# A change to a kernel

A Trainium2 kernel in Tile for eight cores. Each change is traced through the code before it is run; then its result is given, and at the end why.

## The inputs

From the reference program:

~~~python
D_MODEL = 1024
BATCH = 1
SEQ = 256
DEPTH = 2
GRID_W = 64
CTX_LEN = 256
N_MIXERS = 2
N_POOL_LAYERS = (DEPTH + 1) // 2
N_DELTA_LAYERS = DEPTH // 2
NORM_EPS = 1e-6
POOL_WINDOWS = (2, 4, 8, 16)
N_POOL_GROUPS = 4
POOL_GROUP = D_MODEL // N_POOL_GROUPS
DN_HEADS = 8
DN_HEAD_DIM = D_MODEL // DN_HEADS
DN_CONV = 5
DN_CHUNK = 64
PEER_HEADS = 8
PEER_KEY_DIM = 256
PEER_N_KEYS = 128
PEER_N_EXPERTS = PEER_N_KEYS ** 2
PEER_TOPK = 16
PEER_BLOCK = 128
kernel_name = "hybrid_pool_deltanet_peer_dit"
_drawn_inputs = setup_float32
def setup_float32(seed: int = 0) -> dict:
    key = jax.random.key(0)
    ks = jax.random.split(key, 24)
    D = D_MODEL
    f32 = jnp.float32
    nrm = lambda k, shape, s: jax.random.normal(k, shape, f32) * s
    dt = jnp.exp(jax.random.uniform(ks[13], (N_DELTA_LAYERS, 2, DN_HEADS), f32,
                                    minval=float(np.log(1e-3)), maxval=float(np.log(1e-1))))
    return {
        "x": nrm(ks[0], (BATCH, SEQ, D), 1.0),
        "c": nrm(ks[1], (BATCH, D), 1.0),
        "ctx": nrm(ks[2], (BATCH, CTX_LEN, D), 1.0),
        "c_ctx": nrm(ks[3], (D,), 1.0),
        "mod_w": nrm(ks[4], (DEPTH, D, 6 * D), 0.5 * D ** -0.5),
        "mod_b": nrm(ks[5], (DEPTH, 6 * D), 0.02),
        "norm1_g": 1.0 + nrm(ks[6], (DEPTH, D), 0.02),
        "norm2_g": 1.0 + nrm(ks[7], (DEPTH, D), 0.02),
        "pool_w": nrm(ks[8], (N_POOL_LAYERS, N_POOL_GROUPS, POOL_GROUP, POOL_GROUP), POOL_GROUP ** -0.5),
        "pool_scale": 1.0 + nrm(ks[9], (N_POOL_LAYERS, D), 0.1),
        "dn_w_in": nrm(ks[10], (N_DELTA_LAYERS, D, 4 * D + 4 * DN_HEADS), D ** -0.5),
        "dn_conv_w": nrm(ks[11], (N_DELTA_LAYERS, DN_CONV, 3 * D), DN_CONV ** -0.5),
        "dn_a_log": jnp.log(jax.random.uniform(ks[12], (N_DELTA_LAYERS, 2, DN_HEADS), f32, minval=1.0, maxval=16.0)),
        "dn_dt_bias": dt + jnp.log(-jnp.expm1(-dt)),
        "dn_norm_g": 1.0 + nrm(ks[14], (N_DELTA_LAYERS, DN_HEAD_DIM), 0.02),
        "dn_w_out": nrm(ks[15], (N_DELTA_LAYERS, D, D), D ** -0.5),
        "peer_wq": nrm(ks[16], (DEPTH, D, PEER_HEADS * PEER_KEY_DIM), D ** -0.5),
        "peer_keys": nrm(ks[17], (DEPTH, PEER_HEADS, 2, PEER_N_KEYS, PEER_KEY_DIM // 2), (PEER_KEY_DIM // 2) ** -0.5),
        "peer_u": nrm(ks[18], (DEPTH, PEER_N_EXPERTS, D), D ** -0.5),
        "peer_v": nrm(ks[19], (DEPTH, PEER_N_EXPERTS, D), 0.5),
        "final_g": 1.0 + nrm(ks[20], (D,), 0.02),
    }
def setup_float32(seed=0):
    import zlib
    import numpy as np
    out = dict(_drawn_inputs(seed))
    spreads = {}
    factors = {'ctx': 3.055,
     'c_ctx': 4.378,
     'norm1_g': 4.146,
     'norm2_g': 3.287,
     'dn_norm_g': 8.0,
     'final_g': 2.952}
    for name, (base, spread) in spreads.items():
        noise = np.random.default_rng([zlib.crc32(name.encode()), seed]).standard_normal(out[name].shape)
        drawn = base * np.exp(spread * noise) if base else spread * noise
        out[name] = __import__('jax').numpy.asarray(drawn.astype(out[name].dtype))
    for name, factor in factors.items():
        out[name] = (out[name] * factor).astype(out[name].dtype)
    return out
def setup_inputs():
    return {k: jnp.asarray(v).astype(jnp.bfloat16) for k, v in setup_float32(0).items()}
~~~

## The kernel

This version passes the check below. Parts that the changes do not touch are left out, as marked.

~~~python
import numpy as np
import ml_dtypes
import concourse.bass as bass
from concourse import mybir
BF = mybir.dt.bfloat16
F32 = mybir.dt.float32
U32 = mybir.dt.uint32
ACT = mybir.ActivationFunctionType
ALU = mybir.AluOpType
AX = mybir.AxisListType
GROUPS = [list(range(8))]
EPS = 1e-6
NEG = -1.0e30
DBG = None
GA = 4
def input_shard_spec():
    allc = ("core_a", "core_b", "hbm")
    return {
        "mod_w": (None, None, allc),
        "mod_b": (None, allc),
        "peer_wq": (None, None, allc),
        "peer_keys": (None, allc, None, None, None),
        "peer_u": (None, allc, None),
        "peer_v": (None, allc, None),
    }
def _pool_mats():
    out = np.zeros((4, 2, 256, 256), np.float64)
    for wi, w in enumerate((2, 4, 8, 16)):
        def box(n):
            m = np.zeros((n, n))
            for t in range(n):
                lo, hi = max(t - w // 2, 0), min(t - w // 2 + w, n)
                m[t, lo:hi] = 1.0 / (hi - lo)
            return m
        out[wi, 0] = np.kron(box(4), box(64)) - np.eye(256)
        out[wi, 1] = box(256) - np.eye(256)
    t = out.transpose(0, 1, 3, 2).reshape(4, 2, 2, 128, 256)
    return np.ascontiguousarray(t.transpose(3, 0, 1, 2, 4)).reshape(128, -1).astype(ml_dtypes.bfloat16)
SLOTS = [(0, 1, 16, 0), (1, 1, 8, 16), (2, 2, 5, 24), (4, 4, 3, 34), (8, 8, 1, 46)]
NSLOT = 54
def _consts_bf():
    i = np.arange(128)
    ident = np.eye(128)
    iota = np.tile(i[None], (128, 1))
# ... lines 45 to 57 left out
def _consts_f():
    i = np.arange(128)
    ident = np.eye(128)
    tri_f = (i[:, None] <= i[None]).astype(np.float64)
    tri_b = (i[:, None] >= i[None]).astype(np.float64)
    ones = np.ones((128, 128))
    return np.ascontiguousarray(np.concatenate([ident, tri_f, tri_b, ones], 1)).astype(np.float32)
def _bc(ap, dim, n):
    shape = list(ap.shape)
    v = ap.unsqueeze(dim)
    shape.insert(dim, n)
    return v.to_broadcast(shape)
def kernel(tc, ins, outs):
    nc = tc.nc
    out = outs[0]
    pid = nc.partition_id()
    def dbg(name, ap):
        if DBG is not None:
            DBG(name, ap)
    from contextlib import ExitStack
    es = ExitStack()
    const = es.enter_context(tc.sbuf_pool(name="const", bufs=1))
    wp = es.enter_context(tc.sbuf_pool(name="weights", bufs=1))
    pers = es.enter_context(tc.sbuf_pool(name="pers", bufs=1))
    work = es.enter_context(tc.sbuf_pool(name="work", bufs=2))
    ps = es.enter_context(tc.psum_pool(name="ps", bufs=4))
    accp = es.enter_context(tc.psum_pool(name="accp", bufs=1))
    def psum(name="ps"):
        return ps.tile([128, 512], F32, name=name, tag="ps")
    def psum_bf(name="psb"):
        return ps.tile([128, 1024], BF, name=name, tag="ps")
    cin = const.tile([16, 128], BF, name="cin")
    nc.sync.dma_start(out=cin[0:8, :], in_=ins["c"][0, :].rearrange("(k p) -> k p", p=128))
    nc.scalar.dma_start(out=cin[8:16, :], in_=ins["c_ctx"][:].rearrange("(k p) -> k p", p=128))
    cb_np = _consts_bf()
    cbd = nc.inline_tensor(cb_np, name="cbf")
    cb = const.tile([128, 400], BF, name="cb")
    nc.scalar.dma_start(out=cb[:], in_=cbd[:, 0:400])
    identb, iotab, onesb, sel = cb[:, 0:128], cb[:, 128:256], cb[:, 256:384], cb[:, 384:400]
    modwt = wp.tile([128, 16384], BF, name="modwt", tag="vt")
    modws = modwt[:, 0:12288].rearrange("p (l k c) -> p l k c", l=2, k=8)
    for k in range(2):
        nc.sync.dma_start(out=modws[:, 0, 4 * k:4 * k + 4], in_=ins["mod_w"][0, 512 * k:512 * k + 512].rearrange("(k p) c -> p k c", p=128))
    modb = const.tile([12, 128], BF, name="modb")
    nc.sync.dma_start(out=modb[:], in_=ins["mod_b"][:, :].rearrange("l (j c) -> (l j) c", c=128))
    xin = pers.tile([128, 4, 1024], BF, name="xin", tag="slP0")
    xs = pers.tile([128, 4, 1024], BF, name="xs", tag="slP1")
    xT = pers.tile([128, 8, 512], BF, name="xT", tag="slQ0")
    pT = pers.tile([128, 8, 512], BF, name="pT", tag="slQ1")
    pm = pers.tile([128, 4, 2, 2, 256], BF, name="pm", tag="slR0")
    sq = pers.tile([128, 8, 512], BF, name="sq", tag="slR1")
    nc.sync.dma_start(out=xin[:, 0:2, :], in_=ins["x"][0].rearrange("(a p) d -> p a d", p=128))
    nc.sync.dma_start(out=xin[:, 2:4, :], in_=ins["ctx"][0].rearrange("(a p) d -> p a d", p=128))
    grow = const.tile([48, 128], BF, name="grow")
    nc.sync.dma_start(out=grow[0:16, :], in_=ins["norm1_g"][:, :].rearrange("l (k p) -> (l k) p", p=128))
    nc.sync.dma_start(out=grow[16:32, :], in_=ins["norm2_g"][:, :].rearrange("l (k p) -> (l k) p", p=128))
    nc.sync.dma_start(out=grow[32:40, :], in_=ins["pool_scale"][0, :].rearrange("(k p) -> k p", p=128))
    nc.sync.dma_start(out=grow[40:48, :], in_=ins["final_g"][:].rearrange("(k p) -> k p", p=128))
    cf_np = _consts_f()
    cfd = nc.inline_tensor(cf_np, name="cff")
    cf = const.tile([128, cf_np.shape[1]], F32, name="cf")
    identf, trif, trib, onesf = [cf[:, i * 128:(i + 1) * 128] for i in range(4)]
    pm_np = _pool_mats()
    pmd = nc.inline_tensor(pm_np, name="poolm")
    nc.sync.dma_start(out=pm[:], in_=pmd[:, :].rearrange("p (w s k t) -> p w s k t", w=4, s=2, k=2))
    nc.sync.dma_start(out=cf[:, 0:128], in_=cfd[:, 0:128])
    poolw = pers.tile([128, 4, 2, 256], BF, name="poolw", tag="hT")
    wq, keysT, uT, vt, kraw, uraws = {}, {}, {}, {}, {}, {}
    def load_wq(l):
        wq[l] = wp.tile([128, 8, 256], BF, name=f"wq{l}", tag="wq")
        nc.sync.dma_start(out=wq[l][:], in_=ins["peer_wq"][l].rearrange("(k p) c -> p k c", p=128))
        kr = work.tile([128, 2, 128], BF, name="kraw", tag="kraw")
        nc.sync.dma_start(out=kr[:], in_=ins["peer_keys"][l, 0].rearrange("p k d -> k p d"))
        kraw[l] = kr
    def keys_T(l):
        kr = kraw[l]
        kp = psum_bf("kps")
        for p in range(2):
            nc.tensor.transpose(kp[:, p * 128:(p + 1) * 128], kr[:, p, :], identb)
        keysT[l] = wp.tile([128, 2, 128], F32, name=f"keysT{l}", tag="keysT")
        nc.vector.tensor_copy(keysT[l][:], kp[:, 0:256].rearrange("d (p k) -> d p k", p=2))
    def load_u(l, es_=range(16), on_act=lambda e: e % 2 == 1):
        if l not in uT:
            uT[l] = wp.tile([128, 8, 2048], BF, name=f"uT{l}", tag="uT")
        for e in es_:
            if (l, e) in uraws:
                raw = uraws[l, e]
            else:
                raw = work.tile([128, 1024], BF, name="uraw", tag="uraw", bufs=3)
                nc.sync.dma_start(out=raw[:], in_=ins["peer_u"][l, e * 128:(e + 1) * 128, :])
            tp = psum_bf("ups")
            for k in range(8):
                nc.tensor.transpose(tp[:, k * 128:(k + 1) * 128], raw[:, k * 128:(k + 1) * 128], identb)
            dst = uT[l][:, :, e * 128:(e + 1) * 128]
            src = tp[:].rearrange("d (k e) -> d k e", k=8)
            if on_act(e):
                nc.scalar.copy(dst, src)
            else:
                nc.vector.tensor_copy(dst, src)
    def load_v(l):
        vt[l] = wp.tile([128, 16, 1024], BF, name=f"vt{l}", tag="vt")
        for g in range(8):
            nc.sync.dma_start(out=vt[l][:, 2 * g:2 * g + 2, :],
                              in_=ins["peer_v"][l, g * 256:(g + 1) * 256, :].rearrange("(e p) d -> p e d", p=128))
    def silu_from(dst, src, shape, tag):
        e = work.tile(shape, F32, name="sl_e", tag="sl", bufs=1)
        nc.scalar.activation(e[:], src, ACT.Exp, scale=-1.0)
        nc.vector.tensor_scalar(e[:], e[:], 1.0, None, ALU.add)
        nc.vector.reciprocal(e[:], e[:])
        nc.vector.tensor_tensor(dst, src, e[:], ALU.mult)
    cps = psum_bf("cps")
    nc.tensor.transpose(cps[:, 0:16], cin[:], identb[0:16, 0:16])
    ccol = const.tile([128, 16], F32, name="ccol")
    nc.vector.tensor_copy(ccol[:], cps[:, 0:16])
    sc = const.tile([128, 2, 8], BF, name="sc")
    silu_from(sc[:].rearrange("p s k -> p (s k)"), ccol[:], [128, 16], "c")
    iota16 = const.tile([128, 128, 16], BF, name="iota16")
    nc.gpsimd.tensor_copy(iota16[:], _bc(iotab, 2, 16))
    modsT = [None, None]
    gcol = const.tile([128, 48], F32, name="gcol")
    bcol = const.tile([128, 12], F32, name="bcol")
# ... lines 179 to 181 left out
    def gain_cols():
        bps = psum_bf("bps")
        nc.tensor.transpose(bps[:, 0:12], modb[:], identb[0:12, 0:12])
        nc.vector.tensor_copy(bcol[:], bps[:, 0:12])
    def gate_bulk(t):
        nc.vector.tensor_copy(poolw[:, 0, 0, 0:1], t[:, 5, 0:1])
        nc.sync.dma_start(out=poolw[:], in_=ins["pool_w"][0].rearrange("g (k p) o -> p g k o", p=128))
    def mods(l):
        mp = psum("mps")
        for j in range(6):
            for k in range(8):
                nc.tensor.matmul(mp[:, 2 * j:2 * j + 2], modws[:, l, k, j * 128:(j + 1) * 128], sc[:, :, k], start=(k == 0), stop=(k == 7))
        if l == 0:
            gain_cols()
        mrow = const.tile([128, 6, 2], F32, name=f"mrow{l}")
        nc.vector.tensor_tensor(mrow[:], mp[:, 0:12].rearrange("p (j s) -> p j s", s=2), _bc(bcol[:, 6 * l:6 * l + 6], 2, 2), ALU.add)
        if l == 0:
            gate_bulk(mrow)
        mall = pers.tile([128, 8, 12], F32, name=f"mall{l}")
        with tc.collective(replica_groups=GROUPS, shared_outs=[mall[:]], sems=1) as cc:
            (rs,) = cc.sems
            inc = cc.remote_dma_broadcast_einops(mall[:], mrow[:].rearrange("p j s -> p (j s)"), remote_sem=rs, repeat="R p c -> S p R c")
            cc.wait_inc(rs, inc, acquire=[mall[:]])
        modsT[l] = mall[:].rearrange("p r c -> p (r c)").rearrange("p (m k s) -> p s m k", m=6, s=2)
    T = 512
    epsc = const.tile([128, 1], F32, name="epsc")
    nc.vector.memset(epsc[:], EPS)
    ss = const.tile([128, 4], F32, name="ss")
    def rsqrt_ms(dst, src, n):
        nc.scalar.activation(dst, src, ACT.Sqrt, scale=1.0 / n, bias=epsc[0:dst.shape[0], :])
        nc.vector.reciprocal(dst, dst)
    def affine_cols(l, which, gains):
        a = pers.tile([128, 2, 8], F32, name=f"aff{l}{which}")
        m = modsT[l]
        nc.vector.tensor_scalar(a[:], m[:, :, which + 1, :], 1.0, None, ALU.add)
        nc.vector.tensor_tensor(a[:], a[:], _bc(gains, 1, 2), ALU.mult)
        return a, m[:, :, which, :]
    def score_bias(l, b, ns):
        bb = pers.tile([128, ns, 8], BF, name=f"bb{l}")
# ... lines 221 to 226 left out
        qb = pers.tile([128, 2, 2], F32, name=f"qb{l}")
# ... lines 228 to 230 left out
        for st in range(ns):
            for p in range(2):
                nc.tensor.matmul(sbp[:, (st * 2 + p) * 128:(st * 2 + p + 1) * 128], qb[:, p, st:st + 1].to_broadcast([128, 128]),
                                 keysT[l][:, p, :], start=True, stop=True)
        sb = pers.tile([128, 2, 256], F32, name=f"sb{l}", tag="sb")
        nc.vector.tensor_copy(sb[:, 0:ns, :], sbp[:, 0:ns * 256].rearrange("t (s c) -> t s c", s=ns))
        yield sb
    def q_step(l, qps, hu_k, k):
        for p in range(2):
            nc.tensor.matmul(qps[p][:, 0:hu_k.shape[-1]], wq[l][:, k, p * 128:(p + 1) * 128], hu_k, start=(k == 0), stop=(k == 7))
    def finish_scores(l, ntile, qps, sqs, sb, rs_bc):
        n = ntile * 128
        qT = work.tile([128, 2, 512], F32, name="qT", tag="w4")
        nc.scalar.copy(qT[:, 0, 0:n], qps[0][:, 0:n])
        nc.vector.tensor_copy(qT[:, 1, 0:n], qps[1][:, 0:n])
        ssc = accp.tile([128, 512], F32, name="ssc", tag="acc10")
        for a in range(ntile):
            for k in range(8):
                nc.tensor.matmul(ssc[:, a:a + 1], sqs(k)[:, a * 128:(a + 1) * 128], onesb[:, 0:1], start=(k == 0), stop=(k == 7))
        rc = pers.tile([128, 4], F32, name=f"rc{l}")
        rsqrt_ms(rc[:, 0:ntile], ssc[:, 0:ntile], 1024)
        S = pers.tile([128, 4, 2, 128], F32, name="S", tag="S")
        for a2_ in range(ntile // 2):
            sp = psum("sp")
            for a in range(2):
                for p in range(2):
                    nc.tensor.matmul(sp[:, (a * 2 + p) * 128:(a * 2 + p + 1) * 128],
                                     qT[:, p, (2 * a2_ + a) * 128:(2 * a2_ + a + 1) * 128], keysT[l][:, p, :], start=True, stop=True)
            for a in range(2):
                t = 2 * a2_ + a
                nc.vector.scalar_tensor_tensor(S[:, t, :, :].rearrange("t p k -> t (p k)"), sp[:, a * 256:(a + 1) * 256], rc[:, t:t + 1],
                                               sb[:, a2_, :], ALU.mult, ALU.add)
        rbp = accp.tile([128, 512], F32, name="rbp", tag="acc11")
        for a in range(ntile):
            nc.tensor.matmul(rbp[:, a * 128:(a + 1) * 128], rc[:, a:a + 1].to_broadcast([128, 128]), identf, start=True, stop=True)
        nc.scalar.copy(rs_bc[:, 0:n], rbp[:, 0:n])
        dbg(f"S{l}", S[:, 0:ntile])
        return S
    man = tc.manual_schedule(engines={mybir.EngineType.PE, mybir.EngineType.DVE, mybir.EngineType.Activation})
    man.__enter__()
    mods(0)
    rstd0 = const.tile([128, 4], F32, name="rstd0")
    for a in (0, 2):
        nc.scalar.activation(xs[:, a, :], xin[:, a, :], ACT.Square, accum_out=ss[:, a:a + 1])
        nc.vector.scalar_tensor_tensor(xs[:, a + 1, :], xin[:, a + 1, :], 1.0, xin[:, a + 1, :], ALU.mult, ALU.mult,
                                       accum_out=ss[:, a + 1:a + 2])
    def x_transpose(k):
        tp = psum_bf("xtp")
        for a in range(4):
            nc.tensor.transpose(tp[:, a * 128:(a + 1) * 128], xin[:, a, k * 128:(k + 1) * 128], identb)
        if k < 4:
            nc.vector.tensor_copy(xT[:, k, :], tp[:, 0:512])
        else:
            nc.scalar.copy(xT[:, k, :], tp[:, 0:512])
    for k in range(4):
        x_transpose(k)
    rsqrt_ms(rstd0[:], ss[:], 1024)
    for a in range(4):
        nc.vector.tensor_scalar(xs[:, a, :], xin[:, a, :], rstd0[:, a:a + 1], None, ALU.mult)
    for k in range(4, 8):
        x_transpose(k)
    gcol_ps = psum_bf("gps")
    nc.tensor.transpose(gcol_ps[:, 0:48], grow[:], identb[0:48, 0:48])
    nc.vector.tensor_copy(gcol[:], gcol_ps[:, 0:48])
    def pool_mm(k):
        pp = accp.tile([128, 512], F32, name="pp", tag=f"acc{(k // 2) % 2}{k % 2}")
        for s in range(2):
            for kk in range(2):
                nc.tensor.matmul(pp[:, s * 256:(s + 1) * 256], xs[:, 2 * s + kk, k * 128:(k + 1) * 128],
                                 pm[:, k // 2, s, kk, :], start=(kk == 0), stop=(kk == 1))
        return pp
    pps = [pool_mm(k) for k in range(4)]
    load_wq(0)
    uextra = pers.tile([128, 2, 1024], BF, name="uextra", tag="S")
    for e in range(6):
        raw = modwt[:, 12288 + e * 1024:13312 + e * 1024] if e < 4 else uextra[:, e - 4]
        nc.sync.dma_start(out=raw, in_=ins["peer_u"][0, e * 128:(e + 1) * 128, :])
        uraws[0, e] = raw
    a1, _ = affine_cols(0, 0, g1[0])
    gt = pers.tile([128, 2, 8], F32, name="gt")
    nc.vector.tensor_tensor(gt[:], modsT[0][:, :, 2, :], _bc(pscale, 1, 2), ALU.mult)
    def pooled(k):
        for s in range(2):
            sl = slice(s * 256, (s + 1) * 256)
            if s == 0:
                nc.scalar.mul(pT[:, k, sl], pps[k][:, sl], a1[:, s, k:k + 1])
            else:
                nc.vector.tensor_scalar(pT[:, k, sl], pps[k][:, sl], a1[:, s, k:k + 1], None, ALU.mult)
        if k < 4:
            pps.append(pool_mm(k + 4))
    hx = pers.tile([128, 8, 512], F32, name="hx", tag="slX")
    hu = pers.tile([128, 8, 512], BF, name="hu", tag="slP0")
    def mix(o):
        yp = psum("yp")
        for kk in range(2):
            nc.tensor.matmul(yp[:], poolw[:, o // 2, kk, (o % 2) * 128:(o % 2 + 1) * 128], pT[:, 2 * (o // 2) + kk, :],
                             start=(kk == 0), stop=(kk == 1))
        for s in range(2):
            sl = slice(s * 256, (s + 1) * 256)
            nc.vector.scalar_tensor_tensor(hx[:, o, sl], yp[:, sl], gt[:, s, o:o + 1], xT[:, o, sl], ALU.mult, ALU.add)
        for s in range(2):
            sl = slice(s * 256, (s + 1) * 256)
            nc.scalar.mul(hu[:, o, sl], hx[:, o, sl], a2[:, s, o:o + 1])
        if o < 6:
            nc.gpsimd.tensor_tensor(sq[:, o, :], hx[:, o, :], hx[:, o, :], ALU.mult)
        else:
            nc.scalar.activation(sq[:, o, :], hx[:, o, :], ACT.Square)
    a2, b2 = affine_cols(0, 3, g2[0])
    sbg = score_bias(0, b2, 2)
    next(sbg)
    pooled(0)
    pooled(1)
    mix(0)
    pooled(2)
    pooled(3)
    mix(1)
    pooled(4)
    pooled(5)
    mix(2)
    pooled(6)
    pooled(7)
    qps = [accp.tile([128, 512], F32, name="qp", tag=f"acc0{p}") for p in range(2)]
    mix(3)
    keys_T(0)
    q_step(0, qps, hu[:, 0, :], 0)
    load_u(0, (0, 1), lambda e: e % 2 == 0)
    for o in range(4, 8):
        mix(o)
        q_step(0, qps, hu[:, o - 3, :], o - 3)
        if o == 4:
            next(sbg)
        elif o == 5:
            sb0 = next(sbg)
        load_u(0, ((2, 3), (4, 5), (6, 7), (8,))[o - 4], lambda e: e % 2 == 0)
    nc.vector.tensor_copy(modws[:, 1, 0, 0:1], hx[:, 7, 0:1])
    nc.sync.dma_start(out=modws[:, 1], in_=ins["mod_w"][1].rearrange("(k p) c -> p k c", p=128))
    for o in range(5, 8):
        q_step(0, qps, hu[:, o, :], o)
    dbg("hx", hx[:])
    rs_bc = pers.tile([128, 512], F32, name="rs_bc")
    S0 = finish_scores(0, 4, qps, lambda k: sq[:, k, :], sb0, rs_bc)
    hown = pers.tile([128, 8, 4, 16], F32, name="hown")
    nc.vector.tensor_copy(hown[:].rearrange("d k a p -> d (k a) p"),
                          hx[:].rearrange("d k (a r p) -> d (k a) r p", a=4, r=8)[:, :, bass.ds(pid, 1), :].rearrange("d q o p -> d q (o p)"))
    hT = pers.tile([128, 8, 512], BF, name="hT", tag="hT")
    for o in range(8):
        eng = nc.gpsimd if o % 2 else nc.vector
        eng.tensor_tensor(hx[:, o, :], hx[:, o, :], rs_bc[:], ALU.mult)
    for o in range(8):
        nc.scalar.activation(hT[:, o, 0:256], hx[:, o, 0:256], ACT.Identity, scale=a2[:, 0, o:o + 1], bias=b2[:, 0, o:o + 1])
        if o % 2 == 0:
            nc.vector.tensor_scalar(hT[:, o, 256:512], hx[:, o, 256:512], a2[:, 1, o:o + 1], b2[:, 1, o:o + 1], ALU.mult, ALU.add)
        else:
            nc.scalar.activation(hT[:, o, 256:512], hx[:, o, 256:512], ACT.Identity, scale=a2[:, 1, o:o + 1], bias=b2[:, 1, o:o + 1])
    dbg("hT", hT[:])
    man.__exit__(None, None, None)
    def route(l, u, ut, S):
        a0 = u * ut
        V = pers.tile([128, ut, 2, 16], F32, name="V", tag=f"V{u}")
        I = pers.tile([128, ut, 2, 16], U32, name="I", tag=f"I{u}")
        If = pers.tile([128, ut, 2, 16], F32, name="If", tag=f"If{u}")
        for a in range(ut):
            for p in range(2):
                s2 = work.tile([128, 128], F32, name="s2", tag="s2")
                src = S[:, a0 + a, p, :]
                nc.vector.max(V[:, a, p, 0:8], src)
                nc.vector.match_replace(s2[:], V[:, a, p, 0:8], src, NEG)
                nc.vector.max(V[:, a, p, 8:16], s2[:])
                nc.vector.max_index(I[:, a, p, 0:8], V[:, a, p, 0:8], src)
# ... lines 400 to 402 left out
        C = pers.tile([128, ut, NSLOT], F32, name="C", tag=f"C{u}")
        CD = pers.tile([128, ut, NSLOT], F32, name="CD", tag=f"CD{u}")
# ... lines 405 to 408 left out
        SC = pers.tile([128, ut, 16], F32, name="SC", tag=f"SC{u}")
        PO = pers.tile([128, ut, 16], U32, name="PO", tag=f"PO{u}")
        POf = pers.tile([128, ut, 16], F32, name="POf", tag=f"POf{u}")
        for a in range(ut):
            c2 = work.tile([128, NSLOT], F32, name="c2", tag="c2")
# ... lines 414 to 420 left out
        PK = pers.tile([128, ut, 3, 16], F32, name="PK", tag=f"PK{u}")
        nmx = work.tile([128, 4], F32, name="nmx", tag="nmx")
        zs = work.tile([128, 4], F32, name="zs", tag="zs")
# ... lines 424 to 426 left out
        code = work.tile([128, 4, 16], F32, name="code", tag="code")
        for a in range(ut):
            for k in range(16):
                junk = work.tile([128, NSLOT], BF, name="jk", tag="jk")
# ... lines 431 to 434 left out
        ci = work.tile([128, 2, 4, 16], U32, name="ci", tag="ci")
# ... lines 436 to 445 left out
        pks = pers.tile([48, 8, n], BF, name="pks", tag=f"pks{u}")
        nc.vector.tensor_copy(pks[:].rearrange("q s (a p) -> q s a p", p=16),
                              pkp[0:48, 0:ut * 128].rearrange("q (a s p) -> q s a p", a=ut, s=8))
        pkr = pers.tile([128, 3, n], BF, name="pkr", tag=f"pkr{u}")
# ... lines 450 to 455 left out
    def warm_sqrt(src):
        w = work.tile([128, 1], F32, name="warm", tag="warm")
        nc.vector.tensor_scalar(w[:], src, 0.0, 1.0, ALU.mult, ALU.add)
        nc.scalar.activation(w[:], w[:], ACT.Sqrt)
    def gate_matrix(l, u, ut, pkr, hot):
        n = ut * 16
        gs = pers.tile([128, 8, 16, n], BF, name="gs", tag=f"slP{u}")
        for h in range(n // 16):
            c = slice(h * 16, (h + 1) * 16)
            A, B = hot[h % 2]
# ... lines 466 to 468 left out
            for q in range(4):
                gp = psum("gp")
                for j in range(4):
                    nc.tensor.matmul(gp[:, j * 128:(j + 1) * 128], B[:, :, 4 * q + j], A[:, :, 4 * q + j], start=True, stop=True)
                q4 = h * 16 + q * 4
                nc.scalar.copy(gs[:, :, :, q4:q4 + 4].rearrange("e s f t -> e (s f) t"), gp[:].rearrange("e (t g) -> e g t", t=4))
        gr = pers.tile([128, 8, 16, n], BF, name="gr", tag=f"slR{u}")
# ... lines 476 to 481 left out
    def experts_out(l, u, ut, act, gr):
# ... lines 483 to 488 left out
        ysr = pers.tile([128, 2, ut, 1024], BF, name="ysr", tag=f"slP{u}")
        ys, yr = ysr[:, 0], ysr[:, 1]
        ac = [[accp.tile([128, 512], F32, name=f"acc{i}{j}", tag=f"acc{i if ut == 2 else u}{j}") for j in range(2)] for i in range(ut)]
        for e in range(16):
            for a in range(ut):
                for j in range(2):
                    nc.tensor.matmul(ac[a][j][:], act[:, e, a * 128:(a + 1) * 128], vt[l][:, e, j * 512:(j + 1) * 512],
                                     start=(e == 0), stop=(e == 15))
        for a in range(ut):
            nc.vector.tensor_copy(ys[:, a, 0:512], ac[a][0][:])
            nc.scalar.copy(ys[:, a, 512:1024], ac[a][1][:])
        if u == (1, 0)[l]:
            warm_sqrt(ys[:, 0, 0:1])
        with tc.collective(replica_groups=GROUPS, shared_outs=[yr], sems=1) as cc:
            (rs,) = cc.sems
            inc = cc.remote_dma_broadcast_einops(yr.rearrange("q a d -> q (a d)"), ys.rearrange("t a d -> t (a d)"),
                                                 remote_sem=rs, rearrange="R (S p) c -> S (R p) c")
            cc.wait_inc(rs, inc, acquire=[yr])
        yf = psum("yf")
        for k in range(8):
            for a in range(ut):
                nc.tensor.matmul(yf[:, k * n + a * 16:k * n + a * 16 + 16], yr[:, a, k * 128:(k + 1) * 128], sel, start=True, stop=True)
        return yf
    def peer(l, ut, S, hrhs, finish_unit, mid):
        T = 2 * ut * 128
        act = [pers.tile([128, 16, ut * 128], BF, name=f"act{u}", tag=f"slQ{u}") for u in range(2)]
        def experts_in(es_):
            for e in es_:
                if e + 3 < 16 and e + 3 >= (9, 10)[l]:
                    load_u(l, (e + 3,), lambda e: True)
                up = psum("up")
                for k in range(8):
                    nc.tensor.matmul(up[:, 0:T], uT[l][:, k, e * 128:(e + 1) * 128], hrhs(k), start=(k == 0), stop=(k == 7))
                for u in range(2):
                    nc.scalar.activation(act[u][:, e, :], up[:, u * ut * 128:(u + 1) * ut * 128], ACT.Gelu)
        pkr = []
        cuts = (0, 8, 14, 16) if l == 0 else (0, 7, 12, 16)
        for u in range(2):
            experts_in(range(cuts[u], cuts[u + 1]))
            pkr.append(route(l, u, ut, S))
        hots = pers.tile([128, 4, 128, 16], BF, name="hots", tag="slX")
        hot = [(hots[:, 2 * q], hots[:, 2 * q + 1]) for q in range(2)]
        gr = [gate_matrix(l, 0, ut, pkr[0], hot if ut == 2 else hot[0:1])]
        experts_in(range(cuts[2], 16))
        gr.append(gate_matrix(l, 1, ut, pkr[1], hot if ut == 2 else hot[1:2]))
        mid()
        if l == 0:
            for u in range(2):
                finish_unit(u, experts_out(l, u, ut, act[u], gr[u]))
        else:
            fin = finish_unit(0, experts_out(l, 0, ut, act[0], gr[0]))
            next(fin)
            yf1 = experts_out(l, 1, ut, act[1], gr[1])
            for _ in fin:
                pass
            for _ in finish_unit(1, yf1):
                pass
    mods(1)
    load_v(0)
    load_wq(1)
    nc.sync.dma_start(out=cf[:, 128:512], in_=cfd[:, 128:512])
    a11, b11 = affine_cols(1, 0, g1[1])
    a12, b12 = affine_cols(1, 3, g2[1])
    W = {}
    def dn_load():
        slRa = pers.tile([128, 4096], BF, name="slRa", tag="slR0")
        slRb = pers.tile([128, 4096], BF, name="slRb", tag="slR1")
# ... lines 556 to 560 left out
        cbm = pers.tile([128, 2048], BF, name="cbm", tag="S")
        nc.sync.dma_start(out=cbm[:], in_=cbd[:, 400:2448])
        W["lmask"] = [[cbm[:, (d * 7 + l) * 128:(d * 7 + l + 1) * 128] for l in range(7)] for d in range(2)]
        W["amask"] = [cbm[:, 1792 + d * 128:1920 + d * 128] for d in range(2)]
        for j in (1, 0, 2, 3):
            nc.sync.dma_start(out=W["W4"][:, :, j, :],
                              in_=ins["dn_w_in"][0][:, bass.ds(pid * 128 + j * 1024, 128)].rearrange("(k p) c -> p k c", p=128))
        nc.sync.dma_start(out=W["wab"], in_=ins["dn_w_in"][0][:, 4096:4128].rearrange("(k p) c -> p k c", p=128))
        cw = const.tile([15, 128], BF, name="cw")
        for j in range(3):
            nc.sync.dma_start(out=cw[j * 5:(j + 1) * 5, :], in_=ins["dn_conv_w"][0][:, bass.ds(pid * 128 + j * 1024, 128)])
        nc.vector.memset(slRb[:, 0:1560], 0.0)
        cwp = psum_bf("cwp")
        nc.tensor.transpose(cwp[:, 0:15], cw[:], identb[0:15, 0:15])
        cwc = const.tile([128, 15], F32, name="cwc")
# ... lines 576 to 578 left out
        W["hT1"] = pers.tile([128, 2, 8, 8, 32], BF, name="hT1", tag="hT")
    def finish0(u, yf):
        if u == 0:
            dn_load()
        tmpo = work.tile([128, 8, 32], F32, name="tmpo", tag="w4")
# ... lines 584 to 586 left out
        sqo = work.tile([128, 8, 32], BF, name="sqo", tag="sqo")
# ... lines 588 to 591 left out
        rs1 = pers.tile([128, 32], F32, name=f"rs1{u}")
        rsqrt_ms(rs1[:], sp1[:, 0:32], 1024)
        hn = pers.tile([128, 8, 32], BF, name=f"hn{u}")
        t1 = work.tile([128, 8, 32], F32, name="hnt", tag="w4")
# ... lines 596 to 604 left out
        if u == 0:
            slX = pers.tile([128, 2, 2048], F32, name="slXb", tag="slX")
            W["slX"] = slX
            hxs = pers.tile([128, 8, 32], F32, name="hxs")
# ... lines 609 to 614 left out
        if u == 0:
            project(0, 0)
        else:
            load_u(1, range(0, 2), lambda e: True)
            dn_alloc()
            project(0, 1)
            conv(0)
            load_u(1, range(2, 4))
            project(1, 0)
            gates()
            project(1, 1)
            conv(1)
    def project(u, part):
        def h1(k):
            return W["hT1"][:, u, :, k, :].rearrange("d r (a p) -> d a r p", a=2)
        def perm(t):
            return t.rearrange("c (a r p) -> c a r p", a=2, r=8)
        if part == 0:
# ... lines 633 to 635 left out
            abr = work.tile([32, 256], F32, name=f"abr{u}", tag="abr")
            nc.vector.tensor_copy(abr[:], abq[0:32, 0:256])
            W["abr", u] = abr
        js = (1, 0) if part == 0 else (2, 3)[:2 - u]
        pj = psum("pj")
        for x, j in enumerate(js):
# ... lines 642 to 644 left out
            if j == 3:
                zt = pers.tile([128, 256], F32, name="zt", tag="rs_bc")
                nc.vector.tensor_copy(zt[:], sl)
                W["zt"] = zt
            elif j == 0:
                nc.vector.tensor_copy(W["upad"][:, j, u, 2:258], sl)
            else:
                nc.scalar.copy(W["upad"][:, j, u, 2:258], sl)
    def dn_alloc():
        big = wp.tile([128, 16384], BF, name="dnbig", tag="vt")
        boff = [0]
        def sub(n):
            v = big[:, boff[0]:boff[0] + n]
            boff[0] += n
            return v
# ... lines 660 to 667 left out
        Aof = [pers.tile([128, 7, 4, 128], BF, name=f"Aof{d}", tag=f"slQ{d}") for d in range(2)]
        W["dn"] = [cT, sqk, kn, vn] + nine + [atn, zs, ofull, Aof]
    def gates():
        al = pers.tile([128, 2, 16], BF, name="al", tag="C1")
        nc.sync.dma_start(out=al[:, 0, :], in_=ins["dn_a_log"][:, :, :].rearrange("o d h -> o (d h)").to_broadcast([128, 16]))
        nc.sync.dma_start(out=al[:, 1, :], in_=ins["dn_dt_bias"][:, :, :].rearrange("o d h -> o (d h)").to_broadcast([128, 16]))
        alh = const.tile([128, 2, 2], F32, name="alh")
        nc.vector.tensor_copy(alh[:], al[:].rearrange("p x (d h) -> p (x d) h", h=8)[:, :, bass.ds(pid, 1)].rearrange("p (x d) o -> p x (d o)", x=2))
# ... lines 676 to 678 left out
        ab = pers.tile([128, 2, 2, 4], F32, name="ab")
# ... lines 680 to 683 left out
        abe = pers.tile([128, 18], F32, name="abe")
# ... lines 685 to 689 left out
        spl = pers.tile([128, 2, 2, 4], F32, name="spl")
        nc.vector.scalar_tensor_tensor(spl[:].rearrange("t r w a -> t (r w a)"), abf, 0.0, abe[:, 0:16], ALU.max, ALU.add)
        g = pers.tile([128, 2, 4], F32, name="g")
# ... lines 693 to 695 left out
    def conv(s):
        cT, sqk, zs = W["dn"][0], W["dn"][1], W["dn"][14]
        sl = slice(s * 256, (s + 1) * 256)
        for j in (1, 0, 2):
            if j != 0:
                cpt = psum("cp")
            cp = cpt[:, 0:256] if j != 0 else cpt[:, 256:512]
            for tap in range(5):
                nc.tensor.matmul(cp, W["dgm"][:, j * 5 + tap, :], W["upad"][:, j, s, tap:tap + 256], start=(tap == 0), stop=(tap == 4))
# ... lines 705 to 714 left out
    def token_major(s):
        cT, kn, vn = W["dn"][0], W["dn"][2], W["dn"][3]
        tp = psum_bf("kvt")
        for x in range(2):
            for a in range(2):
                t0 = (2 * s + a) * 128
                nc.tensor.transpose(tp[:, (x * 2 + a) * 128:(x * 2 + a + 1) * 128], cT[:, 1 + x, t0:t0 + 128], identb)
        nc.vector.tensor_copy(kn[:, 2 * s:2 * s + 2, :], tp[:, 0:256].rearrange("t (a d) -> t a d", a=2))
        nc.scalar.copy(vn[:, 2 * s:2 * s + 2, :], tp[:, 256:512].rearrange("t (a d) -> t a d", a=2))
    ngb = const.tile([128, 128], BF, name="ngb")
    nc.sync.dma_start(out=ngb[:], in_=ins["dn_norm_g"][:, :].to_broadcast([128, 128]))
    peer(0, 2, S0, lambda k: hT[:, k, :], finish0, lambda: None)
    slX, slRa, lmask, amask = W["slX"], W["slRa"], W["lmask"], W["amask"]
    hxr = slX[:, 0, :].rearrange("d (r k c) -> d r k c", r=8, k=8)
    wouts = []
    for q in range(2):
        w_ = pers.tile([128, 4, 1024], BF, name=f"wout{q}", tag=f"slP{q}")
        nc.sync.dma_start(out=w_[:], in_=ins["dn_w_out"][0, q * 512:(q + 1) * 512].rearrange("(k p) c -> p k c", p=128))
        wouts.append(w_)
    cT, sqk, kn, vn, kg, kbg, vb, Bm, Zm, Tm, Ym, um, wTm, atn, zs, ofull, Aof = W["dn"]
# ... lines 735 to 737 left out
    for j in range(2):
        for a in range(4):
            nc.tensor.matmul(stp[:, j * 4 + a:j * 4 + a + 1], sqk[:, j, a * 128:(a + 1) * 128], onesb[:, 0:1], start=True, stop=True)
    for d in range(2):
        nc.tensor.matmul(stp[:, 8 + d * 4:12 + d * 4], (trif, trib)[d], g[:, d, :], start=True, stop=True)
    nc.tensor.matmul(stp[:, 16:24], onesf, g[:].rearrange("t r a -> t (r a)"), start=True, stop=True)
    gcs = pers.tile([128, 2, 2, 4], F32, name="gcs")
    nc.vector.tensor_copy(gcs[:].rearrange("t x r a -> t (x r a)"), stp[:, 8:24])
    gc, gtot = gcs[:, 0], gcs[:, 1]
    lnr = pers.tile([128, 2, 4], F32, name="lnr")
# ... lines 748 to 750 left out
    rj = pers.tile([128, 2, 4], F32, name="rj")
    nc.vector.tensor_tensor(rj[:], lnk, gc, ALU.subtract)
    sx = pers.tile([128, 5, 2, 4], F32, name="sx")
    nc.vector.tensor_tensor(sx[:, 1], lnk, spl[:, :, 1, :], ALU.subtract)
    nc.vector.tensor_tensor(sx[:, 1], sx[:, 1], gc, ALU.add)
    vc = pers.tile([128, 2, 4], F32, name="vc")
# ... lines 757 to 760 left out
    kk = accp.tile([128, 512], F32, name="kk", tag="acc00")
    for a in range(4):
        c = slice(a * 128, (a + 1) * 128)
        nc.tensor.matmul(kk[:, c], kT[:, c], kT[:, c], start=True, stop=True)
    qk = accp.tile([128, 512], F32, name="qk", tag="acc01")
    for a in range(2):
        c = slice(a * 128, (a + 1) * 128)
        nc.tensor.matmul(qk[:, c], kT[:, c], qT[:, c], start=True, stop=True)
    def decay(d, cols, na):
        r2 = psum("r2")
        for a in range(na):
            nc.tensor.matmul(r2[:, a * 128:(a + 1) * 128], identb, amask[d], start=True, stop=False)
            nc.tensor.matmul(r2[:, a * 128:(a + 1) * 128], cols[:, d, a:a + 1].to_broadcast([128, 128]), identf, start=False, stop=True)
        e2 = work.tile([128, na, 128], F32, name="e2", tag="w4")
        for a in range(na):
            nc.scalar.activation(e2[:, a, :], r2[:, a * 128:(a + 1) * 128], ACT.Exp, bias=rj[:, d, a:a + 1])
        return e2
    AT = um
# ... lines 779 to 798 left out
    rq = pers.tile([128, 4], F32, name="rq")
    nc.scalar.activation(rq[:], lnr[:, 0, :], ACT.Exp)
    def fill(q):
# ... lines 802 to 814 left out
        elif q == 4:
            for d in range(2):
                for a in range(4):
                    nc.scalar.mul(kbg[:, d, a, :], kn[:, a, :], sx[:, 1, d, a:a + 1])
    v4 = lambda t: t.rearrange("j (a i) -> j a i", a=4)
    for l in range(1, 7):
        for d in range(2):
            yp = psum("yp2")
            for a in range(4):
                nc.tensor.matmul(yp[:, a * 128:(a + 1) * 128], Aof[d][:, l, a, :], Zm[:, d, a, :], start=True, stop=True)
            nc.scalar.copy(Ym[:, d], v4(yp[:]))
        for d in range(2):
            zp2 = psum("zp2")
            for a in range(4):
                nc.tensor.matmul(zp2[:, a * 128:(a + 1) * 128], Tm[:, d, a, :], Ym[:, d, a, :], start=True, stop=True)
            nc.vector.tensor_tensor(Zm[:, d], Zm[:, d], v4(zp2[:]), ALU.subtract)
            if l < 6:
                tp2 = psum("tp2")
                for a in range(4):
                    nc.tensor.matmul(tp2[:, a * 128:(a + 1) * 128], Ym[:, d, a, :], Tm[:, d, a, :], start=True, stop=True)
                nc.vector.tensor_tensor(Tm[:, d], Tm[:, d], v4(tp2[:]), ALU.subtract)
        fill(l)
    for d in range(2):
        up_ = psum("up_")
        for a in range(4):
            nc.tensor.matmul(up_[:, a * 128:(a + 1) * 128], Zm[:, d, a, :], vb[:, d, a, :], start=True, stop=True)
        nc.vector.tensor_copy(um[:, d], v4(up_[:]))
        wp_ = psum("wp_")
        for a in range(4):
            nc.tensor.matmul(wp_[:, a * 128:(a + 1) * 128], kbg[:, d, a, :], Zm[:, d, a, :], start=True, stop=True)
        nc.scalar.copy(wTm[:, d], v4(wp_[:]))
    Sf = pers.tile([128, 2, 128], F32, name="Sf")
    Sb = pers.tile([128, 2, 128], BF, name="Sb")
    vnew = pers.tile([128, 2, 128], BF, name="vnew")
    attp = [accp.tile([128, 512], F32, name=f"attp{a}", tag=f"acc{a}0") for a in range(2)]
    qsp = [accp.tile([128, 512], F32, name=f"qsp{d}", tag=f"acc{d}1") for d in range(2)]
    done = [0, 0]
    order = ((2, 3, 0, 1), (3, 2, 1, 0))
    for step in range(4):
        for d in range(2):
            a = order[d][step]
            if step == 0:
                vv = um[:, d, a, :]
            else:
                wsp = psum("wsp")
                nc.tensor.matmul(wsp[:, 0:128], wTm[:, d, a, :], Sb[:, d, :], start=True, stop=True)
                nc.vector.tensor_tensor(vnew[:, d, :], um[:, d, a, :], wsp[:, 0:128], ALU.subtract)
                vv = vnew[:, d, :]
            if a < 2:
                nc.tensor.matmul(qsp[d][:, a * 128:(a + 1) * 128], qT[:, a * 128:(a + 1) * 128], Sb[:, d, :], start=True, stop=True)
                nc.tensor.matmul(attp[a][:, 0:128], atn[:, d, a, :], vv, start=(done[a] == 0), stop=(done[a] == 1))
                done[a] += 1
            if step == 1 and d == 1:
                warm_sqrt(vnew[:, 1, 0:1])
            if step < 3:
                snp = psum("snp")
                nc.tensor.matmul(snp[:, 0:128], kg[:, d, a, :], vv, start=True, stop=True)
                if step == 0:
                    nc.vector.tensor_copy(Sb[:, d, :], snp[:, 0:128])
                    nc.scalar.copy(Sf[:, d, :], snp[:, 0:128])
                else:
                    gl = sx[:, 4, d, a:a + 1]
                    nc.vector.scalar_tensor_tensor(Sb[:, d, :], Sf[:, d, :], gl, snp[:, 0:128], ALU.mult, ALU.add)
                    nc.vector.scalar_tensor_tensor(Sf[:, d, :], Sf[:, d, :], gl, snp[:, 0:128], ALU.mult, ALU.add)
    oT = pers.tile([128, 256], BF, name="oT")
    otp = psum_bf("otp")
    oss = pers.tile([128, 2], F32, name="oss")
    for a in range(2):
        o1 = work.tile([128, 128], F32, name="o1", tag="o1")
# ... lines 884 to 888 left out
        o2 = work.tile([128, 128], F32, name="o2", tag="o2")
        nc.scalar.activation(o2[:], o1[:], ACT.Square, accum_out=oss[:, a:a + 1])
        rsqrt_ms(oss[:, a:a + 1], oss[:, a:a + 1], 128)
        ob = work.tile([128, 128], BF, name="ob", tag="ob")
# ... lines 893 to 896 left out
    keys_T(1)
    load_u(1, range(4, 10))
    with tc.collective(replica_groups=GROUPS, shared_outs=[ofull], sems=1) as cc:
        (rs,) = cc.sems
# ... lines 901 to 908 left out
    qps = [accp.tile([128, 512], F32, name="qp1", tag=f"acc0{p}") for p in range(2)]
    for m in range(8):
# ... lines 911 to 918 left out
        if m < 6:
            nc.gpsimd.tensor_tensor(sq2[:, m, :], hx2[:, m, :], hx2[:, m, :], ALU.mult)
        else:
            nc.scalar.activation(sq2[:, m, :], hx2[:, m, :], ACT.Square)
        if m > 0:
# ... lines 924 to 926 left out
    rs2 = pers.tile([128, 256], F32, name="rs2")
    S1 = finish_scores(1, 2, qps, lambda k: sq2[:, k, :], sb1, rs2)
    hown2 = pers.tile([128, 8, 2, 16], F32, name="hown2")
    nc.vector.tensor_copy(hown2[:].rearrange("d k a p -> d (k a) p"),
                          hx2.rearrange("d k (a r p) -> d (k a) r p", a=2, r=8)[:, :, bass.ds(pid, 1), :].rearrange("d q o p -> d q (o p)"))
    h2 = pers.tile([128, 8, 256], BF, name="h2", tag="hT")
    for k in range(8):
        (nc.gpsimd if k % 2 else nc.vector).tensor_tensor(hx2[:, k, :], hx2[:, k, :], rs2[:], ALU.mult)
        nc.scalar.activation(h2[:, k, :], hx2[:, k, :], ACT.Identity, scale=a12[:, 0, k:k + 1], bias=b12[:, 0, k:k + 1])
    def finish1(a, yf):
        tf = work.tile([128, 8, 16], F32, name="tf", tag="tf")
# ... lines 938 to 940 left out
        sqf = work.tile([128, 8, 16], BF, name="sqf", tag="sqf")
# ... lines 942 to 945 left out
        rsf = work.tile([128, 16], F32, name="rsf", tag="rsf")
        rsqrt_ms(rsf[:], spf[:, 0:16], 1024)
        nc.vector.tensor_tensor(tf[:], hv, _bc(rsf[:], 1, 8), ALU.mult)
        fb = work.tile([128, 8, 16], BF, name="fb", tag="fb")
# ... lines 950 to 953 left out
        fs = work.tile([16, 1024], BF, name="fs", tag="w4")
# ... lines 955 to 957 left out
        with tc.collective(replica_groups=GROUPS, shared_outs=[fr[:, a]], sems=1) as cc:
            (rs,) = cc.sems
            inc = cc.remote_dma_broadcast_einops(fr[:, a], fs[:], remote_sem=rs, repeat="R q c -> S q R c")
            cc.wait_inc(rs, inc, acquire=[fr[:, a]])
        (nc.sync, nc.scalar)[a].dma_start(out=out[0, a * 128:(a + 1) * 128, :].rearrange("(r p) d -> p r d", p=16), in_=fr[:, a])
    fr_box = []
    def alloc_fr():
        fr_box.append(wp.tile([16, 2, 8, 1024], BF, name="fr", tag="uT"))
    class _FR:
        def __getitem__(self, key):
            return fr_box[0][key]
    fr = _FR()
    peer(1, 1, S1, lambda k: h2[:, k, :], finish1, alloc_fr)
    es.close()
~~~

## The check

Each version is built for the chip and then run in the instruction-level simulator with its race detector on. The run must end, and the outputs must be finite and agree with the reference within bounds. A version can fail by a data race, a semaphore race, a deadlock, NaN or inf, wrong values, a read of memory that it has not written, or a refusal by the build. The simulator fills memory that was never written with NaN and refuses most reads of bytes that still belong to an earlier tile. Tile gives a tile its slot at its first write; tiles of one tag take their slots in the order in which the code first writes them, while other ready work may be reordered; a deadlock over slots is found when the kernel is built. The race detector takes semaphore waits and drains, with what follows from them, as order. Queue order serves between TensorE's matmuls and transposes, except in the row-tile case below; on another engine it does not order a compute instruction's write after an earlier compute instruction's read, whatever the distance. It also counts as data races, when nothing orders them, two engines on one PSUM bank and 32-partition quadrant, reads included; two matmuls from different row tiles of one tiling mode into one bank and quadrant; and two Pool instructions in which different Q7 cores both read or both write the same 16 partitions, the cores being counted from each operand's start partition. A wait on an engine's compute instruction covers its earlier compute instructions. Most reads of SBUF or PSUM bytes last written under another tensor's name are refused, padding included.

## Change 1, to the kernel above

~~~diff
--- before.py
+++ after.py
@@ -96,10 +96,6 @@
     identb, iotab, onesb, sel = cb[:, 0:128], cb[:, 128:256], cb[:, 256:384], cb[:, 384:400]
     modwt = wp.tile([128, 16384], BF, name="modwt", tag="vt")
     modws = modwt[:, 0:12288].rearrange("p (l k c) -> p l k c", l=2, k=8)
-    for k in range(2):
-        nc.sync.dma_start(out=modws[:, 0, 4 * k:4 * k + 4], in_=ins["mod_w"][0, 512 * k:512 * k + 512].rearrange("(k p) c -> p k c", p=128))
-    modb = const.tile([12, 128], BF, name="modb")
-    nc.sync.dma_start(out=modb[:], in_=ins["mod_b"][:, :].rearrange("l (j c) -> (l j) c", c=128))
     xin = pers.tile([128, 4, 1024], BF, name="xin", tag="slP0")
     xs = pers.tile([128, 4, 1024], BF, name="xs", tag="slP1")
     xT = pers.tile([128, 8, 512], BF, name="xT", tag="slQ0")
@@ -108,6 +104,10 @@
     sq = pers.tile([128, 8, 512], BF, name="sq", tag="slR1")
     nc.sync.dma_start(out=xin[:, 0:2, :], in_=ins["x"][0].rearrange("(a p) d -> p a d", p=128))
     nc.sync.dma_start(out=xin[:, 2:4, :], in_=ins["ctx"][0].rearrange("(a p) d -> p a d", p=128))
+    for k in range(2):
+        nc.sync.dma_start(out=modws[:, 0, 4 * k:4 * k + 4], in_=ins["mod_w"][0, 512 * k:512 * k + 512].rearrange("(k p) c -> p k c", p=128))
+    modb = const.tile([12, 128], BF, name="modb")
+    nc.sync.dma_start(out=modb[:], in_=ins["mod_b"][:, :].rearrange("l (j c) -> (l j) c", c=128))
     grow = const.tile([48, 128], BF, name="grow")
     nc.sync.dma_start(out=grow[0:16, :], in_=ins["norm1_g"][:, :].rearrange("l (k p) -> (l k) p", p=128))
     nc.sync.dma_start(out=grow[16:32, :], in_=ins["norm2_g"][:, :].rearrange("l (k p) -> (l k) p", p=128))
@@ -119,7 +119,8 @@
     identf, trif, trib, onesf = [cf[:, i * 128:(i + 1) * 128] for i in range(4)]
     pm_np = _pool_mats()
     pmd = nc.inline_tensor(pm_np, name="poolm")
-    nc.sync.dma_start(out=pm[:], in_=pmd[:, :].rearrange("p (w s k t) -> p w s k t", w=4, s=2, k=2))
+    for w in range(4):
+        nc.sync.dma_start(out=pm[:, w], in_=pmd[:, w * 1024:(w + 1) * 1024].rearrange("p (s k t) -> p s k t", s=2, k=2))
     nc.sync.dma_start(out=cf[:, 0:128], in_=cfd[:, 0:128])
     poolw = pers.tile([128, 4, 2, 256], BF, name="poolw", tag="hT")
     wq, keysT, uT, vt, kraw, uraws = {}, {}, {}, {}, {}, {}
@@ -268,7 +269,6 @@
         return S
     man = tc.manual_schedule(engines={mybir.EngineType.PE, mybir.EngineType.DVE, mybir.EngineType.Activation})
     man.__enter__()
-    mods(0)
     rstd0 = const.tile([128, 4], F32, name="rstd0")
     for a in (0, 2):
         nc.scalar.activation(xs[:, a, :], xin[:, a, :], ACT.Square, accum_out=ss[:, a:a + 1])
@@ -289,6 +289,7 @@
         nc.vector.tensor_scalar(xs[:, a, :], xin[:, a, :], rstd0[:, a:a + 1], None, ALU.mult)
     for k in range(4, 8):
         x_transpose(k)
+    mods(0)
     gcol_ps = psum_bf("gps")
     nc.tensor.transpose(gcol_ps[:, 0:48], grow[:], identb[0:48, 0:48])
     nc.vector.tensor_copy(gcol[:], gcol_ps[:, 0:48])
@@ -353,7 +354,6 @@
     mix(3)
     keys_T(0)
     q_step(0, qps, hu[:, 0, :], 0)
-    load_u(0, (0, 1), lambda e: e % 2 == 0)
     for o in range(4, 8):
         mix(o)
         q_step(0, qps, hu[:, o - 3, :], o - 3)
@@ -361,14 +361,15 @@
             next(sbg)
         elif o == 5:
             sb0 = next(sbg)
-        load_u(0, ((2, 3), (4, 5), (6, 7), (8,))[o - 4], lambda e: e % 2 == 0)
     nc.vector.tensor_copy(modws[:, 1, 0, 0:1], hx[:, 7, 0:1])
     nc.sync.dma_start(out=modws[:, 1], in_=ins["mod_w"][1].rearrange("(k p) c -> p k c", p=128))
     for o in range(5, 8):
         q_step(0, qps, hu[:, o, :], o)
+    load_u(0, (0,), lambda e: True)
     dbg("hx", hx[:])
     rs_bc = pers.tile([128, 512], F32, name="rs_bc")
     S0 = finish_scores(0, 4, qps, lambda k: sq[:, k, :], sb0, rs_bc)
+    load_u(0, (1, 2, 3), lambda e: True)
     hown = pers.tile([128, 8, 4, 16], F32, name="hown")
     nc.vector.tensor_copy(hown[:].rearrange("d k a p -> d (k a) p"),
                           hx[:].rearrange("d k (a r p) -> d (k a) r p", a=4, r=8)[:, :, bass.ds(pid, 1), :].rearrange("d q o p -> d q (o p)"))
@@ -514,7 +515,7 @@
         act = [pers.tile([128, 16, ut * 128], BF, name=f"act{u}", tag=f"slQ{u}") for u in range(2)]
         def experts_in(es_):
             for e in es_:
-                if e + 3 < 16 and e + 3 >= (9, 10)[l]:
+                if e + 3 < 16 and e + 3 >= (4, 10)[l]:
                     load_u(l, (e + 3,), lambda e: True)
                 up = psum("up")
                 for k in range(8):
~~~

### Trace

1. The hunks, in order.
 - The `modws[:, 0, ...]` and `modb` loads move behind the `xin` loads on the sync queue.
 - The `pm` load becomes four DMAs, one per `w`.
 - `mods(0)` moves from before the squares to after `x_transpose(7)`.
 - `load_u(0, ...)` for experts 0 and 1 leaves its place just before the `mix` loop, and for experts 2 to 8 it leaves the loop (PSUM tag `ps`, tile `uT`).
 - `load_u(0, (0,))` is placed before `finish_scores` and `load_u(0, (1, 2, 3))` after it, both evacuating on ScalarE.
 - The in-loop threshold in `experts_in` becomes 4 for l = 0, so experts 4 to 15 load there.

2. Moved loads. Does any reader now precede its writer in the code? `modws[:, 0]` and `modb` are read inside `mods(0)` and `gain_cols`, both called far below the new place. `modwt` is still declared first. The reads stay behind the writes.

3. Split `pm`. The row is 4·2·2·256 = 4096 elements. Trip w=0 takes columns 0:1024, w=2 takes 2048:3072, w=3 takes 3072:4096. Each is viewed `(s k t)` with 2·2·256 = 1024, which matches `pm[:, w]`. Coverage is complete and the pieces are disjoint.

4. Moved `mods(0)`. Does something between the old and new place need `modsT[0]`, `bcol` or `poolw`? The squares, `rsqrt_ms(rstd0...)`, the `xs` scaling and the transposes use `xin`, `ss`, `xs`, `xT`, `identb` and `epsc` only. `modsT[0]` is first used by `affine_cols(0, 0, g1[0])`, below. In `ps`, `mps` and `bps` are held together, two of four slots, and the earlier `xtp` tiles drain through copies already issued. `mrow` needs `bcol`, which `gain_cols` writes just before it. Nothing breaks here.

5. Expert coverage. Expert 0, then 1 to 3, are loaded explicitly. In `experts_in`, e=0 gives e+3=3, which is skipped; e=1 loads 4; e=2 loads 5; e=12 loads 15; e=13 gives 16, skipped. Each of the 16 is loaded once, ahead of its own matmul. The values would be right if the order can be carried out.

6. Raw sources. The preload uses `raw = modwt[...] if e < 4 else uextra[:, e - 4]`, so experts 4 and 5 sit in `uextra`, declared `tag="S"` in `pers`, which has `bufs=1`. `finish_scores` declares `S = pers.tile([128, 4, 2, 128], F32, name="S", tag="S")`. Before the change, experts 4 and 5 were transposed at o=5, ahead of `finish_scores`. Now the `uextra` transposes come from `experts_in` at e=1 and e=2, after the first write of `S`. Can that first write ever get the slot?

7. The first write of `S` is the VectorE `scalar_tensor_tensor(S[:, t, :, :]...)`. It needs the single slot, held by `uextra` until its last accessor, the transposes of expert 5, has run. VectorE is under `manual_schedule` here, so the later VectorE work of the block, among it `eng.tensor_tensor(hx[:, o, :], ..., rs_bc[:], ...)` for even o and the `hT[:, o, 256:512]` writes, stands behind it.

8. Could the transposes of experts 4 and 5 run first? Their PSUM tiles come from tag `ps`, whose tiles are first written in code order. After `sp` for a2_=0 and 1 come the `ups` tiles of experts 1, 2, 3, then `up` of e=0, then `ups` of expert 4. With four slots, `sp`0, `sp`1, `ups`1 and `ups`2 fill the tag; even if older slots are counted generously, `ups`3 and `up`(e=0) must reuse slots in turn. `sp`0 is read only by the `S` writes, so it cannot be freed. Four slots then cannot serve `sp`0, `sp`1 and the tiles up to expert 4 unless the later ones recycle.

9. Even with that recycling granted, `up` of e=0 multiplies `hrhs(k)`, which is `hT[:, k, :]`. `hT` needs the scaled `hx`, which needs the VectorE work behind the `S` write. Thus `S` waits for `uextra`'s release, the release waits for the transposes of experts 4 and 5, those follow `up`(e=0) in the tag's order, `up`(e=0) waits for `hT`, and `hT` waits for `S`. The ring closes without any left-out line.

10. The other tenancy: experts 0 to 3 sit in `modwt` (tag `vt`), whose next tile is `vt[0]`. Those transposes and `mods(1)` both precede `load_v(0)` in the code, so that handover is in order. PSUM reads by ScalarE in `load_u` are legal.

11. Weighing: the moved loads, the split `pm` and the moved `mods(0)` hold. The single-slot tag `S` forms a cycle on every schedule that keeps the manual VectorE order and the tag order. Stale bytes would require `uextra` to be released before its accessors, which Tile's release rule excludes. The forecast is a slot deadlock, found when the kernel is built.

Verdict before the run: it deadlocks (chance of passing: 3 in 100).

### Result

The version deadlocked.

~~~text
concourse.bass_interp.DeadlockException: Deadlock detected!
Tile uraw_818 (needed by I-819, InstDMACopy from kernel.py::148) is waiting for a slot of tag 'uraw' (without tag= or offset=, a tile's tag is its name) of pool 'work' (bufs=3); all of that tag's slots are held by uraw_749, uraw_772, uraw_795.
Tile S_537 (needed by I-543, InstTensorScalarPtr from kernel.py::262) is waiting for a slot of tag 'S' (without tag= or offset=, a tile's tag is its name) of pool 'pers' (bufs=1); all of that tag's slots are held by uextra_316.
If the tiles on a line above must be live at the same time, raise bufs= for their tag or give some of them another tag.
Core 0, ins I-544, InstTensorScalarPtr from kernel.py::262 deadlocked waiting for instruction I-543, InstTensorScalarPtr from kernel.py::262 to start in instruction I-544
Core 0, ins I-550, InstTensorScalarPtr from kernel.py::262 deadlocked waiting for instruction I-544, InstTensorScalarPtr from kernel.py::262 to start in instruction I-550
Core 0, ins I-589, InstTensorCopy from kernel.py::374 deadlocked waiting for instruction I-551, InstTensorScalarPtr from kernel.py::262 to start in instruction I-589
Core 0, ins I-591, InstTensorTensor from kernel.py::379 deadlocked waiting for instruction I-589, InstTensorCopy from kernel.py::374 to complete in instruction I-591
Core 0, ins I-592, InstTensorTensor from kernel.py::379 deadlocked waiting for instruction I-589, InstTensorCopy from kernel.py::374 to complete in instruction I-592
Core 0, ins I-593, InstTensorTensor from kernel.py::379 deadlocked waiting for instruction I-591, InstTensorTensor from kernel.py::379 to start in instruction I-593
Core 0, ins I-595, InstTensorTensor from kernels/tile_own_04e900b
~~~

## Trying a fix

Steps 6 to 9 found it: S_537, first written by I-543, waits for uextra_316, still owed the transposes of experts 4 and 5. The uraw_818 line is prefetch behind the same stall. Reading those two experts through `uraw` keeps the deferral and leaves tag `S` free.

~~~diff
--- before.py
+++ after.py
@@ -303,7 +303,6 @@
     pps = [pool_mm(k) for k in range(4)]
     load_wq(0)
-    uextra = pers.tile([128, 2, 1024], BF, name="uextra", tag="S")
-    for e in range(6):
-        raw = modwt[:, 12288 + e * 1024:13312 + e * 1024] if e < 4 else uextra[:, e - 4]
+    for e in range(4):
+        raw = modwt[:, 12288 + e * 1024:13312 + e * 1024]
         nc.sync.dma_start(out=raw, in_=ins["peer_u"][0, e * 128:(e + 1) * 128, :])
         uraws[0, e] = raw
~~~

With `uextra` gone, `S` is the first tenant of its tag, so VectorE reaches `hT` and `up` of expert 0 can run. `load_u` misses `uraws` for experts 4 and 5 and loads them in three recycled `uraw` slots, as for expert 6 onward. Experts 0 to 3 fill exactly columns 12288 to 16384 of `modwt` and are transposed before `load_v(0)`. No space is added; the remaining risk is a fault that the deadlock hid. Chance of passing: 88 in 100.

The patched version passed the check.

The run confirms that the fault is gone and that no second one hid behind it in the check; the patched version was not run on a chip. The patch cures the fault. It gives up the early load of experts 4 and 5 into `uextra`, and keeps every hunk of the change. Transposing both before `finish_scores`, with a threshold of 6 for l = 0, is another place to mend; no run tested it.

## Why change 1 failed

The first half of the rule stands under "The check": a tile gets its slot at its first write; and in `pers`, with `bufs=1`, a tag's next tile waits until the earlier one's accessors are done. Before the change, `load_u(0, ((2, 3), (4, 5), (6, 7), (8,))[o - 4], ...)` transposed experts 4 and 5 at o=5, ahead of `finish_scores`; that order protected the shared tag `S`.

On a chip. The build stops while the instructions are being ordered, so no program exists and nothing reaches a chip.

The trace in hindsight. Step 6 decided it by finding `uextra` and `S` on one single-slot tag with the transposes moved behind the `S` write; steps 7 and 9 closed the ring. Step 4's list of what the code between uses leaves out `rstd0`, which `mods(0)` does not touch. Step 8's list of `ps` tiles is incomplete: `mods(1)` is called before `peer(0, ...)`, so its `mps` comes between the `ups` tile of expert 3 and `up` of e=0; the ring does not depend on it. Step 8 ended undecided on the `ps` slots, and step 9 did without it by granting recycling. Step 9 rests on tag order, which the shown message does not print. The first result confirms the hold on `S` and the VectorE chain. The trace did not foresee the `uraw` wait, which follows from the same stall. The patched version passed with the moved loads, the split `pm` and the moved `mods(0)` in place, which agrees with steps 2 to 4.

To carry over. When reads of a preloaded tile are postponed, look up its tag and `bufs`, and check whether the tag's next tile is first written before those reads in code, and whether the reads depend on that write, through data, an engine's fixed order or the slots of another tag.
